# A change to a kernel

A Trainium2 kernel in Tile. Each change is traced through the code before it is run; then its result is given, and at the end why.

## The inputs

From the reference program:

~~~python
D_MODEL = 1024
BATCH = 1
SEQ = 512
DEPTH = 2
RMS_EPS = 1e-6
D_FF = 2816
DN_HEADS = 4
DN_HEAD_DIM = 128
DN_WIDTH = DN_HEADS * DN_HEAD_DIM
DN_CONV = 5
DN_CHUNK = 64
L2_EPS = 1e-6
POOL_WINDOWS = (2, 4, 8, 16)
POOL_GROUPS = len(POOL_WINDOWS)
POOL_GROUP_DIM = 128
POOL_WIDTH = POOL_GROUPS * POOL_GROUP_DIM
DA_CONFIGS = ((128, 1), (512, 4), (2048, 16))
DA_NGROUPS = len(DA_CONFIGS)
DA_HEADS_PER_GROUP = 4
DA_HEAD_DIM = 64
DA_WIDTH = DA_NGROUPS * DA_HEADS_PER_GROUP * DA_HEAD_DIM
DA_OUT = DA_HEADS_PER_GROUP * DA_HEAD_DIM
DA_BLOCK = 64
ROPE_THETA = 10000.0
MASK_VALUE = -1e30
N_BRANCHES = 3
OFF_DN_QKV = 0
OFF_DN_Z = OFF_DN_QKV + 3 * DN_WIDTH
OFF_DN_BETA = OFF_DN_Z + DN_WIDTH
OFF_DN_A = OFF_DN_BETA + 2 * DN_HEADS
OFF_POOL = OFF_DN_A + 2 * DN_HEADS
OFF_DA = OFF_POOL + POOL_WIDTH
N_IN = OFF_DA + 3 * DA_WIDTH
kernel_name = 'hybrid_bidir_deltanet_pool_dilated_encoder'
_drawn_inputs = setup_inputs
def setup_inputs(seed: int = 0) -> dict:
    key = jax.random.key(seed)
    ks = jax.random.split(key, 26)
    f32 = jnp.float32
    Lr, D, F = DEPTH, D_MODEL, D_FF
    def nrm(k_, shape, scale):
        return jax.random.normal(k_, shape, f32) * scale
    def gain(k_, shape):
        return 1.0 + 0.02 * jax.random.normal(k_, shape, f32)
    a_init = jax.random.uniform(ks[8], (Lr, 2, DN_HEADS), f32, 1.0, 16.0)
    dt = jnp.exp(jax.random.uniform(ks[9], (Lr, 2, DN_HEADS), f32, math.log(1e-3), math.log(1e-1)))
    return {
        'x': jax.random.normal(ks[0], (BATCH, SEQ, D), f32),
        'ffn1_norm': gain(ks[1], (Lr, D)),
        'ffn1_w_gate': nrm(ks[2], (Lr, D, F), D ** -0.5),
        'ffn1_w_up': nrm(ks[3], (Lr, D, F), D ** -0.5),
        'ffn1_w_down': nrm(ks[4], (Lr, F, D), F ** -0.5),
        'mix_norm': gain(ks[5], (Lr, D)),
        'w_in': nrm(ks[6], (Lr, D, N_IN), D ** -0.5),
        'dn_conv': nrm(ks[7], (Lr, DN_CONV, 3 * DN_WIDTH), DN_CONV ** -0.5),
        'dn_a_log': jnp.log(a_init),
        'dn_dt_bias': dt + jnp.log(-jnp.expm1(-dt)),
        'dn_out_norm': gain(ks[10], (Lr, DN_HEAD_DIM)),
        'pool_w': nrm(ks[11], (Lr, POOL_GROUPS, POOL_GROUP_DIM, POOL_GROUP_DIM), POOL_GROUP_DIM ** -0.5),
        'pool_scale': gain(ks[12], (Lr, POOL_WIDTH)),
        'w_proj_a': nrm(ks[13], (Lr, DN_WIDTH, D), DN_WIDTH ** -0.5),
        'w_proj_b': nrm(ks[14], (Lr, POOL_WIDTH, D), POOL_WIDTH ** -0.5),
        'w_proj_c': nrm(ks[15], (Lr, DA_OUT, D), DA_OUT ** -0.5),
        'w_gate': nrm(ks[16], (Lr, D, N_BRANCHES * D), D ** -0.5),
        'b_gate': nrm(ks[17], (Lr, N_BRANCHES * D), 0.01),
        'w_out': nrm(ks[18], (Lr, D, D), D ** -0.5),
        'ffn2_norm': gain(ks[19], (Lr, D)),
        'ffn2_w_gate': nrm(ks[20], (Lr, D, F), D ** -0.5),
        'ffn2_w_up': nrm(ks[21], (Lr, D, F), D ** -0.5),
        'ffn2_w_down': nrm(ks[22], (Lr, F, D), F ** -0.5),
        'final_norm': gain(ks[23], (D,)),
    }
def setup_inputs(seed=0):
    import zlib
    import numpy as np
    out = dict(_drawn_inputs(seed))
    spreads = {}
    factors = {'ffn1_norm': 4.369,
     'mix_norm': 3.026,
     'dn_out_norm': 6.707,
     'pool_scale': 4.969,
     'b_gate': 8.0,
     'ffn2_norm': 5.843,
     'final_norm': 2.907}
    for name, (base, spread) in spreads.items():
        noise = np.random.default_rng([zlib.crc32(name.encode()), seed]).standard_normal(out[name].shape)
        drawn = base * np.exp(spread * noise) if base else spread * noise
        out[name] = jnp.asarray(drawn.astype(out[name].dtype))
    for name, factor in factors.items():
        out[name] = (out[name] * factor).astype(out[name].dtype)
    return out
~~~

## The kernel

This version passes the check below. Parts that the changes do not touch are left out, as marked.

~~~python
import math
from contextlib import ExitStack
import numpy as np
import concourse.bass as bass
import concourse.tile as tile
from concourse import mybir
from concourse._compat import with_exitstack
F32 = mybir.dt.float32
F32R = mybir.dt.float32r
AF = mybir.ActivationFunctionType
ALU = mybir.AluOpType
AX = mybir.AxisListType
P = 128
T = 512
D = 1024
NB = D // P
FF = 2816
NF = FF // P
DEPTH = 2
RMS_EPS = 1e-6
L2_EPS = 1e-6
NEG = -1e30
WK = 4
MG = 14
NW = 4
GC = 0
YORD = "10 11 12 13 20 14 21 15 22 16 23 17 24 25 26 27"
OBL = 0
DNORD = ("k0 k1 k2 G0 k3 q0 G1", "v0", "v1 t0 t1 v2 t2 v3 t3 n0 q1 n1 q2 n2 q3 n3")
ORDER = "p0 p1 a0 p2 a1 P a2 m y"
AHEAD = 1000
AHEAD_E = 5000
TW = 544
CONST = {}
_off = 0
for _n, _w in (("triF", 128), ("triB", 128), ("same", 128), ("sel0", 128), ("sel1", 128),
               ("triFs", 128), ("triBs", 128), ("eye64", 64), ("fold", 16), ("MU", 64), ("ML", 64),
               ("m0", 256), ("m1", 128), ("m2", 128), ("icnt", 64)):
    CONST[_n] = (_off, _w)
    _off += _w
NCONST = _off
def make_consts():
    c = np.zeros((P, NCONST), np.float32)
    def put(n, a):
        o, w = CONST[n]
        c[:, o:o + w] = a
    p = np.arange(P)
    same = (p[:, None] // 64 == p[None, :] // 64)
    triF = same & (p[:, None] <= p[None, :])
    triB = same & (p[:, None] >= p[None, :])
    put("triF", triF)
    put("triB", triB)
    put("same", same)
    put("sel0", np.repeat((p < 64)[:, None], P, 1))
# ... lines 55 to 68 left out
    ic = np.zeros((4, 16))
    for g, w in enumerate((2, 4, 8, 16)):
        for s in range(8):
            for col, t in ((s, s), (8 + s, T - 8 + s)):
                ic[g, col] = 1.0 / (min(T, t + w // 2) - max(0, t - w // 2))
    put("icnt", np.repeat(ic.reshape(1, 64), P, 0))
    half = 32
# ... lines 76 to 79 left out
    return c, np.ascontiguousarray(cs)
class _B:
    pass
@with_exitstack
def trunk(ctx: ExitStack, tc: tile.TileContext, A, out, dbg=None, depth=DEPTH, mark=lambda s: None):
    nc = tc.nc
    V, S, G, PE = nc.vector, nc.scalar, nc.gpsimd, nc.tensor
    PSUM = bass.MemoryType.PSUM
    dbg = dbg or {}
    pc = ctx.enter_context(tc.tile_pool(name="pc", bufs=1))
    pw = ctx.enter_context(tc.tile_pool(name="pw", bufs=4))
    pt_ = ctx.enter_context(tc.tile_pool(name="pt", bufs=4))
    pf = ctx.enter_context(tc.tile_pool(name="pf", bufs=4))
    pr = ctx.enter_context(tc.tile_pool(name="pr", bufs=24))
    pmg = ctx.enter_context(tc.tile_pool(name="pmg", bufs=NB))
    psA = ctx.enter_context(tc.tile_pool(name="psA", bufs=3, space=PSUM))
    psM = ctx.enter_context(tc.tile_pool(name="psM", bufs=5, space=PSUM))
    pd = ctx.enter_context(tc.tile_pool(name="pd", bufs=1, space=bass.MemoryType.DRAM))
    uid = [0]
    def nm(s):
        uid[0] += 1
        return f"{s}_{uid[0]}"
    def T5(dt=F32):
        return pt_.tile([P, TW], dt, tag="t", name=nm("t"))
    def tt():
        return T5()[:, 0:T]
    def tf(w=T):
        return pf.tile([P, TW], F32, tag="f", name=nm("f"))[:, 0:w]
    def ring(dt=F32):
        return pr.tile([P, 1024], dt, tag="r", name=nm("r"))
    def mgt():
        return pmg.tile([P, T], F32, tag="mg", name=nm("mg"))
    def bank():
        return psM.tile([P, T], F32, tag="m", name=nm("m"))
    def small(w, tag, bufs=2):
        return pc.tile([P, w], F32, tag=tag, bufs=bufs, name=nm(tag))
    def f32(ap):
        return ap.bitcast(F32)
    def dump(name, ap):
        if name in dbg:
            nc.sync.dma_start(dbg[name], ap)
    def bc(col, n):
        return col.unsqueeze(2).to_broadcast([col.shape[0], col.shape[1], n])
    cst = pc.tile([P, NCONST], F32, name="cst")
    gain = pc.tile([P, (3 * DEPTH + 1) * NB], F32, name="gain")
    eps = pc.tile([P, 2], F32, name="eps")
    V.memset(eps[:, 0:1], RMS_EPS)
    V.memset(eps[:, 1:2], 4.0 * L2_EPS)
    ones = pc.tile([P, 2], F32, name="ones")
    V.memset(ones, 1.0)
    def C(n):
        o, w = CONST[n]
        return cst[:, o:o + w]
    ident = pc.tile([P, P], F32, name="ident")
    xh = [pc.tile([P, T], F32R, name=f"xh{b}") for b in range(NB)]
    xl = [pc.tile([P, T], F32R, name=f"xl{b}") for b in range(NB)]
    ss = pc.tile([P, T], F32, name="ss")
    R = pc.tile([P, T], F32, name="R")
    xd = pd.tile([NB, P, T], F32, name="xd")
    d0 = pd.tile([T, 8], F32, name="d0")
    dW = pd.tile([T, 4], F32, name="dW")
    gd = pd.tile([2 * NB, P, T], F32, name="gd")
    zd = pd.tile([4, P, T], F32, name="zd")
    dG = pd.tile([2, 32, 64], F32, name="dG")
    early = []
    def rawt():
        return pw.tile([P, WK * P], F32, tag="raw", bufs=5, name=nm("raw"))
    def wpair():
        return (pw.tile([P, WK * P], F32R, tag="wh", name=nm("wh")), pw.tile([P, WK * P], F32R, tag="wl", name=nm("wl")))
    def split(raw, h, l):
        S.activation(h, raw, AF.Copy)
        V.tensor_tensor(out=l, in0=raw, in1=f32(h), op=ALU.subtract)
    def wsplit(src, n, dst=None):
        if early:
            return early.pop(0)
        raw = rawt()
        wh, wl = dst or wpair()
        with tc.high_priority(offset=AHEAD):
            nc.sync.dma_start(raw[:, :n], src)
            split(raw[:, :n], wh[:, :n], wl[:, :n])
        return wh, wl
    units = []
    def queue_behind(ins, unit):
        tc.add_manual_dep(ins.ins, unit.name, mybir.DependencyInfo(mybir.DependencyClass.NoSync, mybir.DependencyReason.DATA), reason="issue_after")
    def gemm(src, rhs, m=P):
        nk = len(rhs)
        acc = psA.tile([P, T], F32, tag="acc", name=nm("acc"))
        o = acc[:m, :]
        k = 0
        while k < nk:
            n = min(WK, nk - k)
            wh, wl = wsplit(src[:, k * m:(k + n) * m], n * m)
            for j in range(n):
                h, l = rhs[k + j]
                a, b = wh[:, j * m:(j + 1) * m], wl[:, j * m:(j + 1) * m]
                PE.matmul(o, a, h, start=(k + j == 0), stop=False)
                PE.matmul(o, a, l, start=False, stop=False)
                last = PE.matmul(o, b, h, start=False, stop=(k + j == nk - 1))
            k += n
        units.append(last.ins)
        return acc
    XR = [(xh[b], xl[b]) for b in range(NB)]
    def prep(b, xt, gi, sq=True):
        gc = gain[:, gi * NB + b:gi * NB + b + 1]
        V.tensor_scalar(out=xh[b], in0=xt, scalar1=gc, scalar2=None, op0=ALU.mult)
        V.scalar_tensor_tensor(out=xl[b], in0=xt, scalar=gc, in1=f32(xh[b]), op0=ALU.mult, op1=ALU.subtract)
        if sq:
            square(b, xt)
    def square(b, xt):
        if b == 0:
            S.activation(ss, xt, AF.Square)
        else:
            q = tt()
            S.activation(q, xt, AF.Square)
            (V if b == NB - 1 else G).tensor_tensor(out=ss, in0=ss, in1=q, op=ALU.add)
    def rsqrt_cols(v, n):
        y = small(n, "rs1")
        u = small(n, "rs2")
        S.activation(u, v, AF.Sqrt)
        V.reciprocal(y, u)
        V.scalar_tensor_tensor(out=u, in0=y, scalar=-0.5, in1=y, op0=ALU.mult, op1=ALU.mult)
        V.tensor_tensor(out=u, in0=u, in1=v, op=ALU.mult)
        V.scalar_tensor_tensor(out=y, in0=u, scalar=1.5, in1=y, op0=ALU.add, op1=ALU.mult)
        return y
    def sqrt_table(col):
        S.activation(small(1, "jk"), col, AF.Sqrt, scale=0.0, bias=ones[:, 0:1])
    def norm():
        with tc.high_priority(offset=AHEAD_E):
            V.tensor_copy(R, rms([ss], 0, 4))
    def rms(parts, b0, b1):
        n = b1 - b0
        p = bank()
        for b in range(b0, b1):
            for i, t in enumerate(parts):
                PE.matmul(p[:, b:b + 1], t[:, b * P:(b + 1) * P], ones[:, 0:1], start=(i == 0), stop=(i == len(parts) - 1))
        v = small(4, "nv")[:, 0:n]
        V.tensor_scalar(out=v, in0=p[:, b0:b1], scalar1=1.0 / D, scalar2=RMS_EPS, op0=ALU.mult, op1=ALU.add)
        y = rsqrt_cols(v, n)
        q = bank()
        for b in range(n):
            PE.transpose(q[:, b * P:(b + 1) * P], y[:, b:b + 1].to_broadcast([P, P]), ident)
        return q[:, 0:n * P]
    def ffn(wg, wu, wd, xs, gi, spill):
        act = []
        for f in range(NF):
# ... lines 225 to 228 left out
            u = gemm(wu[f], XR)
            u1 = tt()
            V.tensor_tensor(out=u1, in0=u, in1=R, op=ALU.mult)
            V.tensor_tensor(out=u1, in0=u1, in1=g1, op=ALU.mult)
            a = ring(F32R)
            split(u1, a[:, 0:T], a[:, T:2 * T])
            act.append((a[:, 0:T], a[:, T:2 * T]))
        sqrt_table(g1[:, 0:1])
        mark('down')
        for d in range(NB):
            if gi is None and d == NB - 1:
                return down_last(wd[d], act, xs)
            y = gemm(wd[d], act)
            V.scalar_tensor_tensor(out=xs[d], in0=y, scalar=0.5, in1=xs[d], op0=ALU.mult, op1=ALU.add)
            if gi is None:
                square(d, xs[d])
                gc = gain[:, 3 * DEPTH * NB + d:3 * DEPTH * NB + d + 1]
# ... lines 246 to 250 left out
    def down_last(src, act, xs):
        nk = len(act)
        ws = []
        for k in range(0, nk, WK):
            n = min(WK, nk - k) * P
            if k < 4 * WK:
                ws.append(wsplit(src[:, k * P:k * P + n], n))
            else:
                t = ring(F32R)
                ws.append(wsplit(src[:, k * P:k * P + n], n, (t[:, 0:T], t[:, T:2 * T])))
        d = NB - 1
        H = T // 2
        x = xs[d]
        q = tt()
        gc = gain[:, 3 * DEPTH * NB + d:3 * DEPTH * NB + d + 1]
        for hf in range(2):
            c = slice(hf * H, hf * H + H)
            acc = psA.tile([P, T], F32, tag="acc", name=nm("acc"))
# ... lines 269 to 276 left out
            with tc.high_priority(offset=AHEAD_E):
                V.scalar_tensor_tensor(out=x[:, c], in0=acc[:, 0:H], scalar=0.5, in1=x[:, c], op0=ALU.mult, op1=ALU.add)
                S.activation(q[:, c], x[:, c], AF.Square)
                S.activation(x[:, c], x[:, c], AF.Copy, scale=gc)
                r = rms([ss, q], 2 * hf, 2 * hf + 2)
                for b2 in range(0, NB, 2):
# ... lines 283 to 297 left out
        S.activation(th, a, AF.Tanh, scale=0.5)
        V.scalar_tensor_tensor(out=a if dst is None else dst, in0=th, scalar=1.0, in1=a, op0=ALU.add, op1=ALU.mult)
        return a
    def deltanet(l, W):
        X = _B()
        X.late = []
        cw = pc.tile([P, 60], F32, tag="cw", bufs=1, name=nm("cw"))
# ... lines 305 to 308 left out
        raw = rawt()
        wh = pw.tile([P, WK * P], F32R, tag="wh", name=nm("wh"))
# ... lines 311 to 316 left out
        pba = psA.tile([P, T], F32, tag="acc", name=nm("acc"))
# ... lines 318 to 321 left out
        V.tensor_tensor(out=ba[:32, :], in0=pba[:32, :], in1=R[:32, :], op=ALU.mult)
# ... lines 323 to 331 left out
        V.tensor_scalar(out=beta, in0=beta, scalar1=0.5, scalar2=0.5, op0=ALU.mult, op1=ALU.add)
        y = small(32, "sp1", 1)
        y3 = y.rearrange("p (e b) -> p e b", b=4)
        V.tensor_tensor(out=y3, in0=bv[:, 8:16, :], in1=bc(ad[:, 8:16], 4), op=ALU.add)
        e = small(32, "sp2", 1)
        V.scalar_tensor_tensor(out=e, in0=y, scalar=-1.0, in1=y, op0=ALU.mult, op1=ALU.min)
# ... lines 338 to 340 left out
        V.tensor_scalar(out=u, in0=e, scalar1=1.0, scalar2=None, op0=ALU.add)
        S.activation(ln, u, AF.Ln)
        c1 = small(32, "sp5", 1)
        V.scalar_tensor_tensor(out=c1, in0=u, scalar=1.0, in1=e, op0=ALU.subtract, op1=ALU.subtract)
        V.reciprocal(u, u)
        V.tensor_tensor(out=c1, in0=c1, in1=u, op=ALU.mult)
        V.tensor_tensor(out=ln, in0=ln, in1=c1, op=ALU.subtract)
        V.scalar_tensor_tensor(out=y, in0=y, scalar=0.0, in1=ln, op0=ALU.max, op1=ALU.add)
# ... lines 349 to 351 left out
        V.scalar_tensor_tensor(out=g.rearrange("p (e b) -> p e b", b=4), in0=y3, scalar=-1.0, in1=bc(ea, 4), op0=ALU.mult, op1=ALU.mult)
# ... lines 353 to 366 left out
        V.tensor_tensor(out=ge[:, 128:160], in0=pg[:, 128:160], in1=gc, op=ALU.subtract)
# ... lines 368 to 376 left out
        E = []
# ... lines 378 to 398 left out
        U = [None] * 4
        def head(ts, h):
            return ts[h // 2][:, (h % 2) * T:(h % 2 + 1) * T]
        def keys(h):
            mark('k')
            conv(gemm(W[h], XR), cw[:, h * 5:h * 5 + 5], head(kT, h))
        def gram(hf):
            mark('KK')
            pk = pkk[hf] = bank()
            for n in range(8):
                for e_ in range(2):
                    o = n // 4 * T + (2 * (n % 4) + e_) * 64
                    kc = kT[hf][:, o:o + 64]
                    PE.matmul(pk[64 * e_:64 * e_ + 64, n * 64:n * 64 + 64], kc, kc, start=True, stop=True)
            dg = tt().rearrange("p (n c) -> p n c", c=64)
            V.tensor_tensor(out=dg, in0=pk.rearrange("p (n c) -> p n c", c=64), in1=C("eye64").unsqueeze(1).to_broadcast([P, 8, 64]), op=ALU.mult)
            V.tensor_reduce(out=kv[:, 8 * hf:8 * hf + 8], in_=dg, axis=AX.X, op=ALU.add)
        def queries(h):
            mark('q')
            conv(gemm(W[8 + h], XR), cw[:, (8 + h) * 5:(8 + h) * 5 + 5], head(qT, h))
        def qnorm(h):
            mark('qn')
            pq = bank()
            for b in range(4):
                PE.transpose(pq[:, b * P:(b + 1) * P], head(qT, h)[:, b * P:(b + 1) * P], ident)
            for b in range(4):
                S.activation(pq[:, b * P:(b + 1) * P], pq[:, b * P:(b + 1) * P], AF.Square, accum_out=qv[:, 4 * h + b:4 * h + b + 1])
        def values(h):
            mark('v')
            vs[h] = conv(gemm(W[4 + h], XR), cw[:, (4 + h) * 5:(4 + h) * 5 + 5], None)
        def vrows(h):
            mark('vt')
            pv = bank()
            for b in range(4):
                PE.transpose(pv[:, b * P:(b + 1) * P], vs[h][:, b * P:(b + 1) * P], ident)
            u = U[h] = ring()
            for di in range(2):
                V.tensor_tensor(out=u[:, di * T:(di + 1) * T].rearrange("p (b v) -> p b v", b=4),
                                in0=pv.rearrange("p (b v) -> p b v", b=4),
                                in1=bc(vsc[:, 16 * di + 4 * h:16 * di + 4 * h + 4], P), op=ALU.mult)
        for tok in DNORD[0].split():
            {"k": keys, "G": gram, "q": queries, "n": qnorm, "v": values}[tok[0]](int(tok[1]))
        mark('kcols')
        V.tensor_scalar(out=kv, in0=kv, scalar1=4 * L2_EPS, scalar2=None, op0=ALU.add)
# ... lines 443 to 446 left out
        V.tensor_tensor(out=irk, in0=kv, in1=rk, op=ALU.mult)
        Dc = small(32, "Dc", 1)
        V.tensor_tensor(out=Dc[:, 0:16], in0=beta[:, 0:16], in1=rk2, op=ALU.mult)
        V.tensor_tensor(out=Dc[:, 16:32], in0=beta[:, 16:32], in1=rk2, op=ALU.mult)
        nDb = small(16, "nDb", 1)
        V.tensor_scalar(out=nDb, in0=Dc[:, 16:32], scalar1=-1.0, scalar2=None, op0=ALU.mult)
        kwc = small(16, "kwc", 1)
        V.tensor_tensor(out=kwc, in0=Dc[:, 0:16], in1=eG[:, 0:16], op=ALU.mult)
        vsc = small(32, "vsc", 1)
        V.tensor_tensor(out=vsc[:, 0:16], in0=beta[:, 0:16], in1=rk, op=ALU.mult)
        V.tensor_scalar(out=vsc[:, 0:16], in0=vsc[:, 0:16], scalar1=0.5, scalar2=None, op0=ALU.mult)
        V.tensor_scalar(out=vsc[:, 16:32], in0=irk, scalar1=0.5, scalar2=None, op0=ALU.mult)
# ... lines 459 to 462 left out
        for tok in DNORD[1].split():
# ... lines 464 to 474 left out
        for tok in DNORD[2].split():
            {"v": values, "t": vrows, "q": queries, "n": qnorm}[tok[0]](int(tok[1]))
        V.tensor_scalar(out=qv, in0=qv, scalar1=4 * L2_EPS, scalar2=None, op0=ALU.add)
        def kTc(h, c):
            o = (h % 2) * T + c * 64
            return kT[h // 2][:, o:o + 64]
# ... lines 481 to 495 left out
        X_ = ring()
# ... lines 497 to 500 left out
        for j in range(31):
            tm = pc.tile([P, 256], F32, tag="tm", bufs=1, name=nm("tm"))
# ... lines 503 to 511 left out
        M = [[ring(), ring()], [ring(), ring()]]
# ... lines 513 to 547 left out
        def Mt(di, h, b):
            o = ((h % 2) * 4 + b) * P
            return M[di][h // 2][:, o:o + P]
# ... lines 551 to 563 left out
        KD, WQ = [], []
# ... lines 565 to 592 left out
        ST = ring()
# ... lines 594 to 614 left out
        for s in range(8):
            for di in range(2):
# ... lines 617 to 620 left out
                if s > 0:
# ... lines 622 to 635 left out
                    for h in range(4):
                        i = 16 * di + 4 * h + b
                        S.activation(od_[r0:r0 + 64, h * P:(h + 1) * P], p1[r1:r1 + 64, h * P:(h + 1) * P], AF.Copy, scale=eGs[r1:r1 + 64, i:i + 1])
                    if not first:
                        G.tensor_tensor(out=oS[b][r0:r0 + 64, :], in0=oS[b][r0:r0 + 64, :], in1=od_[r0:r0 + 64, :], op=ALU.add)
                if s < 7:
                    p2 = bank()
                    for h in range(4):
                        PE.matmul(p2[:, h * P:(h + 1) * P], KD[h][r0:r0 + 64, di * T + b * P:di * T + (b + 1) * P],
                                  U[h][r0:r0 + 64, di * T + b * P:di * T + (b + 1) * P], start=True, stop=True)
                    if s == 0:
                        V.tensor_copy(Sd, p2)
                    else:
                        for h in range(4):
                            i = 16 * di + 4 * h + b
                            V.scalar_tensor_tensor(out=Sd[:, h * P:(h + 1) * P], in0=Sd[:, h * P:(h + 1) * P], scalar=gl[e_][:, i:i + 1],
                                                   in1=p2[:, h * P:(h + 1) * P], op0=ALU.mult, op1=ALU.add)
                done[b] = done.get(b, 0) + 1
                if done[b] == 4:
                    ready.append((s, b))
            while ready and (s == 7 or ready[0][0] + OBL < s):
                out_block(ready.pop(0)[1])
        dump("oS", oS2[0])
        X.oS, X.ocol, X.qv = oS, ocol, qv
        return X
    def dn_out(X, l):
        v = small(16, "ov", 1)
        V.tensor_scalar(out=v, in0=X.qv, scalar1=P * RMS_EPS, scalar2=None, op0=ALU.mult)
        V.scalar_tensor_tensor(out=v, in0=X.ocol, scalar=1.0 / P, in1=v, op0=ALU.mult, op1=ALU.add)
        rs = rsqrt_cols(v, 16)
        on = small(1, "on", 1)
        nc.sync.dma_start(on, A["onorm"][l])
        V.tensor_scalar(out=on, in0=on, scalar1=0.5, scalar2=None, op0=ALU.mult)
        for b in range(4):
            V.tensor_tensor(out=X.oS[b].rearrange("p (h v) -> p h v", h=4), in0=X.oS[b].rearrange("p (h v) -> p h v", h=4),
                            in1=bc(rs[:, b:16:4], P), op=ALU.mult)
        YA = []
        for h in range(4):
            p = bank()
            for b in range(4):
                PE.transpose(p[:, b * P:(b + 1) * P], X.oS[b][:, h * P:(h + 1) * P], ident)
            y = tt()
            nc.scalar.dma_start(y, zd[h])
            V.scalar_tensor_tensor(out=y, in0=p, scalar=on[:, 0:1], in1=y, op0=ALU.mult, op1=ALU.mult)
            r = ring(F32R)
            split(y, r[:, 0:T], r[:, T:2 * T])
            YA.append((r[:, 0:T], r[:, T:2 * T]))
            dump(f"ya{h}", y)
        return YA
    def rope(acc, dst, g, cs):
        raw, rot = tf(), tf()
        with tc.high_priority(offset=AHEAD_E):
            S.activation(raw, acc, AF.Copy)
        for a in range(2):
            nc.scalar.dma_start(rot[64 * a:64 * a + 32, :], raw[64 * a + 32:64 * a + 64, :])
            nc.scalar.dma_start(rot[64 * a + 32:64 * a + 64, :], raw[64 * a:64 * a + 32, :])
        view = (lambda z: z) if g == 0 else (lambda z: z.rearrange("p (m r) -> p m r", r=4))
        dv = dst if g == 0 else dst.rearrange("p (r m) -> p m r", r=4)
        with tc.high_priority(offset=AHEAD_E):
# ... lines 695 to 697 left out
    def attention(l, W):
        cs = ring()
        nc.sync.dma_start(cs, A["cs"])
        V.tensor_tensor(out=cs.rearrange("p (a t) -> p a t", a=2), in0=cs.rearrange("p (a t) -> p a t", a=2),
                        in1=R.unsqueeze(1).to_broadcast([P, 2, T]), op=ALU.mult)
        st = small(96, "st", 1)
        OG = {}
        qkv = {}
        def project(g):
            mark(f'da{g}')
            q, k = ring(), ring()
            for o, t in enumerate((q, k)):
                for hp in range(2):
                    acc = gemm(W[6 * g + 2 * o + hp], XR)
                    rope(acc, t[:, hp * T:(hp + 1) * T], g, cs)
            vt = ring()
            vx = T5() if g == 0 else None
            for hp in range(2):
                acc = gemm(W[6 * g + 4 + hp], XR)
                vf = tf()
                with tc.high_priority(offset=AHEAD_E):
                    V.tensor_tensor(out=vf, in0=acc, in1=R, op=ALU.mult)
                p = bank()
                if g == 0:
                    p2 = bank()
                    PE.transpose(p[:64, 0:P], vf[:, 0:64], ident)
                    for s in range(1, 4):
                        PE.transpose(p[:, s * P:(s + 1) * P], vf[:, s * P - 64:s * P + 64], ident)
                    PE.transpose(p2[:64, 0:P], vf[:, 448:512], ident)
                    S.activation(vx[:64, hp * P:(hp + 1) * P], p2[:64, 0:P], AF.Copy)
                    S.activation(vt[:64, hp * P:(hp + 1) * P], p[:64, 0:P], AF.Copy)
                    o3 = vt.rearrange("p (s c) -> p s c", c=256)[:, 1:4, hp * P:(hp + 1) * P]
                    S.activation(o3, p[:, P:T].rearrange("p (s c) -> p s c", c=P), AF.Copy)
                else:
                    for r in range(4):
                        PE.transpose(p[:, r * P:(r + 1) * P], vf[:, r:T:4], ident)
                    o3 = vt.rearrange("p (s c) -> p s c", c=256)[:, :, hp * P:(hp + 1) * P]
                    S.activation(o3, p.rearrange("p (s c) -> p s c", c=P), AF.Copy)
            qkv[g] = (q, k, vt, vx)
        def attend(g):
            q, k, vt, vx = qkv[g]
            mark(f'att{g}')
            og = ring()
            kw = 256 if g == 0 else P
            for ip in (0, 2):
                po = bank()
                batches = []
                for tiles_ in ([(ip,), (ip + 1,)] if g == 0 else [(ip, ip + 1)]):
                    for par in range(2):
                        batches.append([(i, h) for i in tiles_ for h in (par, par + 2)])
                for ent in batches:
                    ne = len(ent)
                    i0, par = ent[0]
                    lo = 64 if (g == 0 and i0 == 0) else 0
                    hi = 192 if (g == 0 and i0 == 3) else kw
                    hb = 64 * par
                    pS = bank()
                    for x, (i, h) in enumerate(ent):
                        ho = (h // 2) * T
                        k0 = 128 * i - 64 if g == 0 else 128 * i
                        PE.matmul(pS[:, x * kw + lo:x * kw + hi], q[hb:hb + 64, ho + i * P:ho + (i + 1) * P],
                                  k[hb:hb + 64, ho + k0 + lo:ho + k0 + hi], start=True, stop=True)
                    sm, pe = tt(), tt()
                    s3 = sm.rearrange("p (e k) -> p e k", e=ne)[:, :, lo:hi]
                    mk = C("m%d" % g)[:, lo:hi].unsqueeze(1).to_broadcast([P, ne, hi - lo])
                    V.tensor_tensor(out=s3, in0=pS.rearrange("p (e k) -> p e k", e=ne)[:, :, lo:hi], in1=mk, op=ALU.add)
                    c0 = g * 32 + i0 * 8
                    mv = st[:, c0:c0 + 8 * (ne // 2)].rearrange("p (i x) -> p i x", x=8)[:, :, par:4:2]
                    V.tensor_reduce(out=mv, in_=s3.rearrange("p (i e) k -> p i e k", e=2), axis=AX.X, op=ALU.max)
                    nb = small(4, "nbt", 4)
                    V.tensor_scalar(out=nb[:, 0:ne].rearrange("p (i x) -> p i x", x=2), in0=mv, scalar1=-0.125, scalar2=None, op0=ALU.mult)
                    for x, (i, h) in enumerate(ent):
                        cd = g * 32 + i * 8 + 4 + h
                        S.activation(sm[:, x * kw + lo:x * kw + hi], sm[:, x * kw + lo:x * kw + hi], AF.Exp, bias=nb[:, x:x + 1], scale=0.125,
                                     accum_out=st[:, cd:cd + 1])
                    pT = bank()
                    ks = []
                    for x, (i, h) in enumerate(ent):
                        for s in range(kw // P):
                            a, b_ = max(lo, s * P), min(hi, s * P + P)
                            PE.transpose(pT[:b_ - a, len(ks) * P:(len(ks) + 1) * P], sm[:, x * kw + a:x * kw + b_], ident)
                            ks.append((i, h, s, b_ - a))
                    if all(n == P for _, _, _, n in ks):
                        V.tensor_copy(pe, pT)
                    else:
                        for y, (i, h, s, n) in enumerate(ks):
                            V.tensor_copy(pe[:n, y * P:(y + 1) * P], pT[:n, y * P:(y + 1) * P])
                    for y, (i, h, s, n) in enumerate(ks):
                        t_ = i + s
                        vv = vx[:n, h * 64:h * 64 + 64] if t_ == 4 else vt[:n, t_ * 256 + h * 64:t_ * 256 + h * 64 + 64]
                        o_ = (i - ip) * 256 + h * 64
                        PE.matmul(po[:, o_:o_ + 64], pe[:n, y * P:(y + 1) * P], vv, start=(s == 0), stop=(s == kw // P - 1))
                S.activation(og[:, ip * 256:(ip + 2) * 256], po, AF.Copy)
            OG[g] = og
            if g == 0:
                nc.sync.dma_start(d0.rearrange("(b p) s -> p b s", p=P), st[:, 0:32].rearrange("p (b s) -> p b s", s=8))
        def merge():
            mark('merge')
            s0 = small(32, "s0", 1)
            nc.sync.dma_start(s0.rearrange("p (r s) -> p r s", s=8), d0.rearrange("(m r) s -> m r s", r=4))
            sv = [s0.rearrange("p (i s) -> p i s", s=8)] + [st[:, 32 * g:32 * g + 32].rearrange("p (i s) -> p i s", s=8) for g in (1, 2)]
            mx = small(16, "mx", 1)
            m3 = mx.rearrange("p (i h) -> p i h", h=4)
            V.tensor_tensor(out=m3, in0=sv[0][:, :, 0:4], in1=sv[1][:, :, 0:4], op=ALU.max)
            V.tensor_tensor(out=m3, in0=m3, in1=sv[2][:, :, 0:4], op=ALU.max)
            we = small(48, "we", 1)
            for g in range(3):
                V.tensor_tensor(out=we[:, 16 * g:16 * g + 16].rearrange("p (i h) -> p i h", h=4), in0=sv[g][:, :, 0:4], in1=m3, op=ALU.subtract)
            S.activation(we, we, AF.Exp, scale=0.125)
            zz = small(48, "zz", 1)
            for g in range(3):
                V.tensor_tensor(out=zz[:, 16 * g:16 * g + 16].rearrange("p (i h) -> p i h", h=4),
                                in0=we[:, 16 * g:16 * g + 16].rearrange("p (i h) -> p i h", h=4), in1=sv[g][:, :, 4:8], op=ALU.mult)
            V.tensor_tensor(out=zz[:, 0:16], in0=zz[:, 0:16], in1=zz[:, 16:32], op=ALU.add)
            V.tensor_tensor(out=zz[:, 0:16], in0=zz[:, 0:16], in1=zz[:, 32:48], op=ALU.add)
            V.reciprocal(zz[:, 0:16], zz[:, 0:16])
            V.tensor_tensor(out=we.rearrange("p (g x) -> p g x", g=3), in0=we.rearrange("p (g x) -> p g x", g=3),
                            in1=zz[:, 0:16].unsqueeze(1).to_broadcast([P, 3, 16]), op=ALU.mult)
            nc.sync.dma_start(dW.rearrange("(m r) h -> m r h", r=4), we[:, 0:16].rearrange("p (r h) -> p r h", h=4))
            w0 = small(16, "w0", 1)
            nc.sync.dma_start(w0.rearrange("p (b h) -> p b h", h=4), dW.rearrange("(b p) h -> p b h", p=P))
            ycr = ring()
            yc = [ycr[:, 0:T], ycr[:, T:2 * T]]
            for g in (1, 2, 0):
                wcol = w0 if g == 0 else we[:, 16 * g:16 * g + 16]
                V.tensor_tensor(out=OG[g].rearrange("p (x d) -> p x d", d=64), in0=OG[g].rearrange("p (x d) -> p x d", d=64),
                                in1=bc(wcol, 64), op=ALU.mult)
                for f in range(2):
                    p = bank()
                    for i in range(4):
                        PE.transpose(p[:, i * P:(i + 1) * P], OG[g][:, i * 256 + f * P:i * 256 + (f + 1) * P], ident)
                    if g == 0:
                        V.tensor_tensor(out=yc[f], in0=p, in1=yc[f], op=ALU.add)
                        continue
                    yv = yc[f].rearrange("p (m r) -> p r m", r=4)
                    pv = p.rearrange("p (r m) -> p r m", r=4)
                    if g == 1:
                        S.activation(yv, pv, AF.Copy)
                    else:
                        V.tensor_tensor(out=yv, in0=pv, in1=yv, op=ALU.add)
            YC = []
            for f in range(2):
                dump(f"yc{f}", yc[f])
                r = ring(F32R)
                split(yc[f], r[:, 0:T], r[:, T:2 * T])
                YC.append((r[:, 0:T], r[:, T:2 * T]))
            return YC
        return project, attend, merge
    def pooling(l, W):
        pw2 = tt()
        nc.sync.dma_start(pw2, A["poolw"][l])
        psc = small(4, "psc", 1)
        nc.sync.dma_start(psc, A["pscale"][l])
        YB = []
        for g, win in enumerate((2, 4, 8, 16)):
            acc = gemm(W[g], XR)
            u = tf(TW)
            with tc.high_priority(offset=AHEAD_E):
                V.memset(u[:, 0:16], 0.0)
                V.memset(u[:, 16 + T:TW], 0.0)
                V.tensor_tensor(out=u[:, 16:16 + T], in0=acc, in1=R, op=ALU.mult)
            cur, hw = u, 0
            step = 1
            lo, hi = 0, TW
            while step < win:
                nx = T5()
                if step == 1:
                    lo, hi = lo + 1, hi
                    V.tensor_tensor(out=nx[:, lo:hi], in0=cur[:, lo - 1:hi - 1], in1=cur[:, lo:hi], op=ALU.add)
                else:
                    s = step // 2
                    lo, hi = lo + s, hi - s
                    V.tensor_tensor(out=nx[:, lo:hi], in0=cur[:, lo - s:hi - s], in1=cur[:, lo + s:hi + s], op=ALU.add)
                cur = nx
                step *= 2
            ic = C("icnt")[:, g * 16:g * 16 + 16]
            ed = small(16, "ed")
            for c0, t0 in ((0, 0), (8, T - 8)):
                V.tensor_tensor(out=ed[:, c0:c0 + 8], in0=cur[:, 16 + t0:24 + t0], in1=ic[:, c0:c0 + 8], op=ALU.mult)
                V.tensor_tensor(out=ed[:, c0:c0 + 8], in0=ed[:, c0:c0 + 8], in1=u[:, 16 + t0:24 + t0], op=ALU.subtract)
            o = u[:, 16:16 + T]
            V.scalar_tensor_tensor(out=o, in0=cur[:, 16:16 + T], scalar=1.0 / win, in1=o, op0=ALU.mult, op1=ALU.subtract)
            V.tensor_copy(o[:, 0:8], ed[:, 0:8])
            V.tensor_copy(o[:, T - 8:T], ed[:, 8:16])
            p = bank()
            PE.matmul(p, pw2[:, g * P:(g + 1) * P], o, start=True, stop=True)
            r = ring(F32R)
            S.activation(r[:, 0:T], p, AF.Copy, scale=psc[:, g:g + 1])
            V.scalar_tensor_tensor(out=r[:, T:2 * T], in0=p, scalar=psc[:, g:g + 1], in1=f32(r[:, 0:T]), op0=ALU.mult, op1=ALU.subtract)
            YB.append((r[:, 0:T], r[:, T:2 * T]))
        return YB
    def mixer(l, gi):
        W = A["win"][l]
        hb = pc.tile([P, 24], F32, tag="hb", bufs=1, name=nm("hb"))
        nc.sync.dma_start(hb, A["bgate"][l])
        V.tensor_scalar(out=hb, in0=hb, scalar1=0.5, scalar2=None, op0=ALU.mult)
        def gate(br, d, t):
            acc = gemm(A["wgt"][l][br * NB + d], XR)
            with tc.high_priority(offset=AHEAD_E):
                V.tensor_tensor(out=t, in0=acc, in1=R, op=ALU.mult)
            S.activation(t, t, AF.Tanh, scale=0.5, bias=hb[:, br * NB + d:br * NB + d + 1])
        mark('dn')
        X = deltanet(l, W)
        mark('gates_a')
        u0 = len(units)
        mg = []
        for d in range(NB):
            t = mgt()
            gate(0, d, t)
            mg.append(t)
        mark('gates_bc')
        for br in (1, 2):
            for d in range(NB if br == 1 else GC):
                t = tf()
                gate(br, d, t)
                nc.scalar.dma_start(gd[(br - 1) * NB + d], t)
        if MG is not None:
            queue_behind(X.late[0], units[u0 + MG])
        mark('z')
        for h in range(4):
            acc = gemm(W[12 + h], XR)
            z = tf()
            with tc.high_priority(offset=AHEAD_E):
                V.tensor_tensor(out=z, in0=acc, in1=R, op=ALU.mult)
            th = tf()
            S.activation(th, z, AF.Tanh, scale=0.5)
            V.scalar_tensor_tensor(out=z, in0=th, scalar=1.0, in1=z, op0=ALU.add, op1=ALU.mult)
            nc.scalar.dma_start(zd[h], z)
        mark('dnout')
        YA = dn_out(X, l)
        mark('att')
        project, attend, merge = attention(l, W[20:38])
        for tok in ORDER.split():
            if tok[0] == "p":
                project(int(tok[1]))
            elif tok[0] == "a":
                attend(int(tok[1]))
            elif tok == "P":
                mark('pool')
                YB = pooling(l, W[16:20])
            elif tok == "m":
                YC = merge()
            else:
                for d in range(NB):
                    mark('ya')
                    y = gemm(A["wpa"][l][d], YA)
                    V.scalar_tensor_tensor(out=mg[d], in0=mg[d], scalar=1.0, in1=y, op0=ALU.add, op1=ALU.mult)
        for br, d in [(int(c[0]), int(c[1])) for c in YORD.split()]:
            yy, wp = ((YB, "wpb"), (YC, "wpc"))[br - 1]
            t = tf()
            if br == 2 and d >= GC:
                gate(2, d, t)
            else:
                nc.scalar.dma_start(t, gd[(br - 1) * NB + d])
            mark(f'y{br}')
            y = gemm(A[wp][l][d], yy)
            V.scalar_tensor_tensor(out=t, in0=t, scalar=1.0, in1=y, op0=ALU.add, op1=ALU.mult)
            G.tensor_tensor(out=mg[d], in0=mg[d], in1=t, op=ALU.add)
        mark('wo')
        MR = []
        for d in range(NB):
            r = ring(F32R)
            split(mg[d], r[:, 0:T], r[:, T:2 * T])
            MR.append((r[:, 0:T], r[:, T:2 * T]))
        xs = []
        for d in range(NB):
# ... lines 964 to 967 left out
            prep(d, x, gi)
            xs.append(x)
        return xs
    xs = [mgt() for _ in range(NB)]
    V.memset(R, 0.0)
    wb = bank()
    for _ in range(NW):
        PE.matmul(wb[:, 0:256], R[:, 0:P], R[:, 0:256], start=True, stop=True)
    half = WK * P
    first = [A[n][0, 0][:, c * half:(c + 1) * half] for n in ("f1g", "f1u") for c in (0, 1)]
    raws = [rawt() for _ in first]
    early += [wpair() for _ in first]
    with tc.high_priority(offset=AHEAD):
        sqrt_table(ones[:, 1:2])
        nc.sync.dma_start(gain, A["gain"])
        for k, j in (("w", 0), ("x", 0), ("x", 1), ("x", 2), ("x", 3), ("w", 2), ("x", 4), ("w", 1), ("x", 5), ("x", 6), ("x", 7), ("w", 3)):
            if k == "w":
                nc.sync.dma_start(raws[j], first[j])
                split(raws[j], *early[j])
                continue
            nc.sync.dma_start(xs[j], A["x"][j])
            gc = gain[:, j:j + 1]
            S.activation(xh[j], xs[j], AF.Copy, scale=gc)
            V.scalar_tensor_tensor(out=xl[j], in0=xs[j], scalar=gc, in1=f32(xh[j]), op0=ALU.mult, op1=ALU.subtract)
            q = ss if j == 0 else tt()
            if j == 0:
                G.tensor_tensor(out=q, in0=xs[j], in1=xs[j], op=ALU.mult)
            else:
                S.activation(q, xs[j], AF.Square)
            if j == 6:
                last_q = q
            elif j == 7:
                V.tensor_tensor(out=q, in0=q, in1=last_q, op=ALU.add)
                V.tensor_tensor(out=ss, in0=ss, in1=q, op=ALU.add)
            elif j > 0:
                G.tensor_tensor(out=ss, in0=ss, in1=q, op=ALU.add)
        nc.sync.dma_start(ident, A["ident"])
    nc.sync.dma_start(cst, A["cst"])
    for l in range(depth):
        norm()
        mark('ffn1')
        ffn(A["f1g"][l], A["f1u"][l], A["f1d"][l], xs, 3 * l + 1, True)
        norm()
        xs = mixer(l, 3 * l + 2)
# ... lines 1012 to 1015 left out
def layout(inp):
    i = {k: np.asarray(v) for k, v in inp.items()}
    L = DEPTH
    o = {}
    def tiles(w, cols=P):
        w = np.asarray(w)
        k, n = w.shape[-2] // P, w.shape[-1] // cols
        w = w.reshape(L, k, P, n, cols).transpose(0, 3, 2, 1, 4)
        return np.ascontiguousarray(w).reshape(L, n, P, k * cols)
# ... lines 1025 to 1052 left out
def kernel(**inputs):
# ... lines 1054 to 1057 left out
    for name, a in layout(inputs).items():
        a = np.ascontiguousarray(a)
        arrays[f"in_{name}_dram"] = a
        aps[name] = nc.dram_tensor(f"in_{name}_dram", a.shape, mybir.dt.from_np(a.dtype), kind="ExternalInput").ap()
    out = nc.dram_tensor("out_0_dram", (NB, P, T), F32, kind="ExternalOutput").ap()
# ... lines 1063 to 1068 left out
~~~

## The check

Each version is built for the chip and then run in the instruction-level simulator with its race detector on. The run must end, and the outputs must be finite and agree with the reference within bounds. A version can fail by a data race, a semaphore race, a deadlock, NaN or inf, wrong values, a read of memory that it has not written, or a refusal by the build. The simulator fills memory that was never written with NaN and refuses most reads of bytes that still belong to an earlier tile. Tile gives a tile its slot at its first write; tiles of one tag take their slots in the order in which the code first writes them, while other ready work may be reordered; a deadlock over slots is found when the kernel is built. The race detector takes semaphore waits and drains, with what follows from them, as order. Queue order serves between TensorE's matmuls and transposes, except in the row-tile case below; on another engine it does not order a compute instruction's write after an earlier compute instruction's read, whatever the distance. It also counts as data races, when nothing orders them, two engines on one PSUM bank and 32-partition quadrant, reads included; two matmuls from different row tiles of one tiling mode into one bank and quadrant; and two Pool instructions in which different Q7 cores both read or both write the same 16 partitions, the cores being counted from each operand's start partition. A wait on an engine's compute instruction covers its earlier compute instructions. Most reads of SBUF or PSUM bytes last written under another tensor's name are refused, padding included.

## Change 1, to the kernel above

~~~diff
--- before.py
+++ after.py
@@ -27,7 +27,8 @@
 YORD = "10 11 12 13 20 14 21 15 22 16 23 17 24 25 26 27"
 OBL = 0
 DNORD = ("k0 k1 k2 G0 k3 q0 G1", "v0", "v1 t0 t1 v2 t2 v3 t3 n0 q1 n1 q2 n2 q3 n3")
-ORDER = "p0 p1 a0 p2 a1 P a2 m y"
+ORDER = "p0 a0/6 p1 p2 D a1/4 P D a2/4 y D m"
+ALAG = 2
 AHEAD = 1000
 AHEAD_E = 5000
 TW = 544
@@ -159,6 +160,13 @@
             split(raw[:, :n], wh[:, :n], wl[:, :n])
         return wh, wl
     units = []
+    side, pace = [], [0, 0]
+    def step():
+        if side:
+            pace[0] += 1
+            if pace[0] >= pace[1]:
+                pace[0] = 0
+                side.pop(0)()
     def queue_behind(ins, unit):
         tc.add_manual_dep(ins.ins, unit.name, mybir.DependencyInfo(mybir.DependencyClass.NoSync, mybir.DependencyReason.DATA), reason="issue_after")
     def gemm(src, rhs, m=P):
@@ -173,8 +181,11 @@
                 h, l = rhs[k + j]
                 a, b = wh[:, j * m:(j + 1) * m], wl[:, j * m:(j + 1) * m]
                 PE.matmul(o, a, h, start=(k + j == 0), stop=False)
+                step()
                 PE.matmul(o, a, l, start=False, stop=False)
+                step()
                 last = PE.matmul(o, b, h, start=False, stop=(k + j == nk - 1))
+                step()
             k += n
         units.append(last.ins)
         return acc
@@ -736,61 +747,77 @@
             qkv[g] = (q, k, vt, vx)
         def attend(g):
             q, k, vt, vx = qkv[g]
-            mark(f'att{g}')
-            og = ring()
+            og = OG[g] = ring()
             kw = 256 if g == 0 else P
+            B = []
             for ip in (0, 2):
-                po = bank()
-                batches = []
                 for tiles_ in ([(ip,), (ip + 1,)] if g == 0 else [(ip, ip + 1)]):
                     for par in range(2):
-                        batches.append([(i, h) for i in tiles_ for h in (par, par + 2)])
-                for ent in batches:
-                    ne = len(ent)
-                    i0, par = ent[0]
-                    lo = 64 if (g == 0 and i0 == 0) else 0
-                    hi = 192 if (g == 0 and i0 == 3) else kw
-                    hb = 64 * par
-                    pS = bank()
-                    for x, (i, h) in enumerate(ent):
-                        ho = (h // 2) * T
-                        k0 = 128 * i - 64 if g == 0 else 128 * i
-                        PE.matmul(pS[:, x * kw + lo:x * kw + hi], q[hb:hb + 64, ho + i * P:ho + (i + 1) * P],
-                                  k[hb:hb + 64, ho + k0 + lo:ho + k0 + hi], start=True, stop=True)
-                    sm, pe = tt(), tt()
-                    s3 = sm.rearrange("p (e k) -> p e k", e=ne)[:, :, lo:hi]
-                    mk = C("m%d" % g)[:, lo:hi].unsqueeze(1).to_broadcast([P, ne, hi - lo])
-                    V.tensor_tensor(out=s3, in0=pS.rearrange("p (e k) -> p e k", e=ne)[:, :, lo:hi], in1=mk, op=ALU.add)
-                    c0 = g * 32 + i0 * 8
-                    mv = st[:, c0:c0 + 8 * (ne // 2)].rearrange("p (i x) -> p i x", x=8)[:, :, par:4:2]
-                    V.tensor_reduce(out=mv, in_=s3.rearrange("p (i e) k -> p i e k", e=2), axis=AX.X, op=ALU.max)
-                    nb = small(4, "nbt", 4)
-                    V.tensor_scalar(out=nb[:, 0:ne].rearrange("p (i x) -> p i x", x=2), in0=mv, scalar1=-0.125, scalar2=None, op0=ALU.mult)
-                    for x, (i, h) in enumerate(ent):
-                        cd = g * 32 + i * 8 + 4 + h
-                        S.activation(sm[:, x * kw + lo:x * kw + hi], sm[:, x * kw + lo:x * kw + hi], AF.Exp, bias=nb[:, x:x + 1], scale=0.125,
-                                     accum_out=st[:, cd:cd + 1])
-                    pT = bank()
-                    ks = []
-                    for x, (i, h) in enumerate(ent):
-                        for s in range(kw // P):
-                            a, b_ = max(lo, s * P), min(hi, s * P + P)
-                            PE.transpose(pT[:b_ - a, len(ks) * P:(len(ks) + 1) * P], sm[:, x * kw + a:x * kw + b_], ident)
-                            ks.append((i, h, s, b_ - a))
-                    if all(n == P for _, _, _, n in ks):
-                        V.tensor_copy(pe, pT)
-                    else:
-                        for y, (i, h, s, n) in enumerate(ks):
-                            V.tensor_copy(pe[:n, y * P:(y + 1) * P], pT[:n, y * P:(y + 1) * P])
-                    for y, (i, h, s, n) in enumerate(ks):
-                        t_ = i + s
-                        vv = vx[:n, h * 64:h * 64 + 64] if t_ == 4 else vt[:n, t_ * 256 + h * 64:t_ * 256 + h * 64 + 64]
-                        o_ = (i - ip) * 256 + h * 64
-                        PE.matmul(po[:, o_:o_ + 64], pe[:n, y * P:(y + 1) * P], vv, start=(s == 0), stop=(s == kw // P - 1))
-                S.activation(og[:, ip * 256:(ip + 2) * 256], po, AF.Copy)
-            OG[g] = og
-            if g == 0:
-                nc.sync.dma_start(d0.rearrange("(b p) s -> p b s", p=P), st[:, 0:32].rearrange("p (b s) -> p b s", s=8))
+                        b = _B()
+                        b.ip, b.par, b.ent = ip, par, [(i, h) for i in tiles_ for h in (par, par + 2)]
+                        b.lo = 64 if (g == 0 and tiles_[0] == 0) else 0
+                        b.hi = 192 if (g == 0 and tiles_[0] == 3) else kw
+                        B.append(b)
+            po = {}
+            def scores(b):
+                mark(f'att{g}')
+                ne, lo, hi, hb = len(b.ent), b.lo, b.hi, 64 * b.par
+                pS = bank()
+                for x, (i, h) in enumerate(b.ent):
+                    ho = (h // 2) * T
+                    k0 = 128 * i - 64 if g == 0 else 128 * i
+                    PE.matmul(pS[:, x * kw + lo:x * kw + hi], q[hb:hb + 64, ho + i * P:ho + (i + 1) * P],
+                              k[hb:hb + 64, ho + k0 + lo:ho + k0 + hi], start=True, stop=True)
+                sm = b.sm = tt()
+                s3 = sm.rearrange("p (e k) -> p e k", e=ne)[:, :, lo:hi]
+                mk = C("m%d" % g)[:, lo:hi].unsqueeze(1).to_broadcast([P, ne, hi - lo])
+                V.tensor_tensor(out=s3, in0=pS.rearrange("p (e k) -> p e k", e=ne)[:, :, lo:hi], in1=mk, op=ALU.add)
+                c0 = g * 32 + b.ent[0][0] * 8
+                mv = st[:, c0:c0 + 8 * (ne // 2)].rearrange("p (i x) -> p i x", x=8)[:, :, b.par:4:2]
+                V.tensor_reduce(out=mv, in_=s3.rearrange("p (i e) k -> p i e k", e=2), axis=AX.X, op=ALU.max)
+                nb = small(4, "nbt", 4)
+                V.tensor_scalar(out=nb[:, 0:ne].rearrange("p (i x) -> p i x", x=2), in0=mv, scalar1=-0.125, scalar2=None, op0=ALU.mult)
+                for x, (i, h) in enumerate(b.ent):
+                    cd = g * 32 + i * 8 + 4 + h
+                    S.activation(sm[:, x * kw + lo:x * kw + hi], sm[:, x * kw + lo:x * kw + hi], AF.Exp, bias=nb[:, x:x + 1], scale=0.125,
+                                 accum_out=st[:, cd:cd + 1])
+            def turn(b):
+                mark(f'att{g}')
+                pT = bank()
+                pe = b.pe = tt()
+                b.ks = []
+                for x, (i, h) in enumerate(b.ent):
+                    for s in range(kw // P):
+                        a, b_ = max(b.lo, s * P), min(b.hi, s * P + P)
+                        PE.transpose(pT[:b_ - a, len(b.ks) * P:(len(b.ks) + 1) * P], b.sm[:, x * kw + a:x * kw + b_], ident)
+                        b.ks.append((i, h, s, b_ - a))
+                if all(n == P for _, _, _, n in b.ks):
+                    V.tensor_copy(pe, pT)
+                else:
+                    for y, (i, h, s, n) in enumerate(b.ks):
+                        V.tensor_copy(pe[:n, y * P:(y + 1) * P], pT[:n, y * P:(y + 1) * P])
+            def weigh(b, y):
+                mark(f'att{g}')
+                if b.ip not in po:
+                    po[b.ip] = bank()
+                i, h, s, n = b.ks[y]
+                t_ = i + s
+                vv = vx[:n, h * 64:h * 64 + 64] if t_ == 4 else vt[:n, t_ * 256 + h * 64:t_ * 256 + h * 64 + 64]
+                o_ = (i - b.ip) * 256 + h * 64
+                PE.matmul(po[b.ip][:, o_:o_ + 64], b.pe[:n, y * P:(y + 1) * P], vv, start=(s == 0), stop=(s == kw // P - 1))
+                if y == 3 and b is [c for c in B if c.ip == b.ip][-1]:
+                    S.activation(og[:, b.ip * 256:(b.ip + 2) * 256], po[b.ip], AF.Copy)
+                    if g == 0 and b.ip == 2:
+                        nc.sync.dma_start(d0.rearrange("(b p) s -> p b s", p=P), st[:, 0:32].rearrange("p (b s) -> p b s", s=8))
+            steps = []
+            for j in range(len(B) + ALAG):
+                if j < len(B):
+                    steps.append(lambda b=B[j]: scores(b))
+                if j >= ALAG:
+                    b = B[j - ALAG]
+                    steps.insert(len(steps) - (j < len(B)), lambda b=b: turn(b))
+                    steps += [lambda b=b, y=y: weigh(b, y) for y in range(4)]
+            return steps
         def merge():
             mark('merge')
             s0 = small(32, "s0", 1)
@@ -931,7 +958,11 @@
             if tok[0] == "p":
                 project(int(tok[1]))
             elif tok[0] == "a":
-                attend(int(tok[1]))
+                side.extend(attend(int(tok[1])))
+                pace[:] = [0, int(tok[3:])]
+            elif tok == "D":
+                while side:
+                    side.pop(0)()
             elif tok == "P":
                 mark('pool')
                 YB = pooling(l, W[16:20])
~~~

### Trace

1. The hunks, in order.
- `ORDER` becomes "p0 a0/6 p1 p2 D a1/4 P D a2/4 y D m"; `ALAG = 2` is new.
- `side`, `pace`, `step()`: after every `pace[1]` calls one queued closure is traced.
- - `gemm` calls `step()` after each matmul, with its `acc` group (pool psA, 3 slots) open until the last one.
- `attend` returns closures `scores`, `turn`, `weigh`; touches tags "t" (4 slots: `sm`, `pe`), "m" (5 banks: `pS`, `pT`, `po`), "r" (24 slots: `og`), "nbt", `st`, `d0`.
- `mixer`: "a" queues the closures, "D" drains them.

2. The step list for g=0, 8 batches. At j=2 `steps.insert(len(steps) - 1, turn)` puts T0 before S2; at j=8, 9 `(j < len(B))` is 0 and the insert appends. The order is S0 S1, T0 S2 W0×4, T1 S3 W1×4, ..., T5 S7 W5×4, T6 W6×4, T7 W7×4: 48 closures. For g=1, 2 there are 4 batches and 24 closures. `b.ks` has 2×2 entries for g=0 and 4×1 otherwise, so `range(4)` fits. Defaults `b=b, y=y` bind correctly. Every turn follows its scores and precedes its weighs.

3. Pacing. A gemm on `XR` has 8×3 = 24 calls. p1 and p2 hold 12 gemms, 288 calls, at pace 6 exactly 48 closures. Pooling has 4 gemms, 96 calls, at pace 4 all 24 closures: closures 1-6 fall in gemm g=0, 7-12 in g=1, 13-18 in g=2, 19-24 in g=3. "y" has 8 gemms of 4×3 = 12 calls, 96 calls, again 24 closures.

4. Does interleaving break accumulation? The Trainium skill, "PSUM — Partial Sum Buffer", states that a first matmul clears the written-bits of its own bank only. `acc` lies in psA, the side matmuls in psM, so `acc` is untouched. In `po` for g=0 the weighs run y=0 (s=0, start), y=1 (s=1, stop), y=2 (next head, start), y=3: each group closes before the next start in that bank. Intervening starts hit other banks. `po` columns: ip=0 covers i∈{0,1}, h∈0..3, all 512 columns before the copy at the last batch with y=3. No fault here.

5. Tag "t" in the a0 phase. Writes in order: sm0, sm1, pe0, sm2, pe1, sm3, ... From the 5th on, a write needs the release of a tile, with 4 slots. pe1 (5th) can take the slot of sm0, released by T0's transposes. By sm3 (6th), pe0 is released too, by W0, and sm1 by T1, traced just before. `vx = T5() if g == 0` also carries tag "t", written in p0 and read only when `t_ == 4`, that is i=3, s=1, batches 6 and 7. It holds one slot throughout, leaving 3. Recount: sm0, sm1, pe0 fill them; sm2 needs sm0, whose readers are T0's transposes, needing only a bank: free. After W0: sm1, sm2 live. T1: pe1 takes the third; sm1 is released; sm3 takes it; W1 frees pe1. Steady state peaks at 3 plus `vx` = 4. It fits. The end of `rope` is left out, so any "t" use there is not counted.

6. Tag "t" in the a1 phase, with pooling. `vx` is released by W7 of g=0. `pw2 = tt()` is written at the head of `pooling` and read by `PE.matmul(p, pw2[:, g * P:...], o, ...)` for every g up to 3, so it holds one slot to the end. Three remain. Gemm g=0 traces S0, S1, T0, S2, W0 y=0, W0 y=1. Writes: pw2, sm0, sm1, pe0, then sm2 in the slot of sm0. Live after that gemm: pw2, sm1, pe0, sm2, four of four.

7. Next in code comes pooling g=0, win=2: `nx = T5()` and `V.tensor_tensor(out=nx[:, lo:hi], ...)`, call it nxA. It needs a slot. Which release can happen without nxA? pe0 is released after W0 y=2, 3, traced inside gemm g=1. Those matmuls depend on pe0, `vt` and `po[0]`, all present, not on nxA. Since other ready work may be reordered, they can issue and free pe0; nxA takes it. nxA is released by the `ed` ops and the `scalar_tensor_tensor`, which need no "t" slot. This trip closes.

8. Gemm g=1 traces closures 7-12: W0 y=2, 3, T1, S3, W1 y=0, 1. Writes: pe1, then sm3. pe1 takes nxA's slot or sm1's (T1's transposes release sm1 once `pT` has a bank); sm3 takes the other. Live: pw2, sm2, pe1, sm3. Pooling g=1, win=4, writes two tiles: nxB at step=1 and nxC at step=2, and `V.tensor_tensor(out=nx, in0=cur..., in1=cur...)` reads nxB while first writing nxC, so both need slots together. pe1 is freed by W1 y=2, 3 when pulled ahead, giving nxB. For nxC one of pw2, sm2, sm3 must go. sm2 is released by T2's transposes into a new `pT` of tag "m".

9. Can T2's transposes run before nxC? Tiles of one tag are first written in code order. Tag "m" order: ... pT1, pS3, then pooling's `p = bank()` for g=1, then in gemm g=2 (closures 13-18: W1 y=2, 3, T2, W2 y=0..2) pT2 and `po[2]`. So pT2 is first written after `p` of g=1. That `p` is written by `PE.matmul(p, pw2[...], o, ...)`, which reads `o`, written by `V.scalar_tensor_tensor(out=o, in0=cur[:, 16:16 + T], ...)` with `cur` = nxC. Hence nxC needs a slot; sm2 needs pT2; pT2 follows `p`; `p` needs nxC. sm3 waits on pT3, later still. pw2 is read by that same `p` matmul and later ones. nxB is read by the write of nxC itself. All four slots (pw2, sm2, sm3, nxB) wait on nxC: a cycle, independent of schedule.

10. Check of step 7 against the same rule: W0 y=2, 3 write `po[0]`, first written at closure 5, before pooling's `p`, so no order blocks them. The same holds for W1 y=2, 3, both ip=0. The batches for g=1 are (ip0,par0), (ip0,par1), (ip2,par0), (ip2,par1), confirming this. The cycle first arises at win=4.

11. Remaining places. Tag "m" in the a0 phase: `po` held, plus pS, pT, and `p` of `project` for g=1, 2, each released by its own copy: within 5. Tag "r": cs, YA 4, nine qkv tiles, three `og`, YB 4 give at most 21, fewer after releases; under 24. `merge` now runs last; `st`, `d0` and `OG` are all written before it, and "y" needs only `YA` and `mg`. `mark` accepts any string. No new operand type or engine appears, and no pool grows.

12. Weighing. Accumulation, indices and first reads close. The slot cycle on tags "t" and "m" at pooling win=4 in layer 0 is certain given the per-tag first-write order, and a deadlock over slots is found at build, before any run. The forecast is a deadlock.

Verdict before the run: it deadlocks (chance of passing: 7 in 100).

### Result

The version deadlocked.

~~~text
DeadlockException: Deadlock detected!
Tile hb_2714_13742 (needed by I-13743, InstDMACopy from kernel.py::919) is waiting for a slot of tag 'hb' of pool 'pc' (bufs=1); all of that tag's slots are held by hb_562_2924.
Tile psc_3422_17416 (needed by I-17417, InstDMACopy from kernel.py::877) is waiting for a slot of tag 'psc' of pool 'pc' (bufs=1); all of that tag's slots are held by psc_1270_6598.
Tile mg_1560_7920 (needed by I-7921, InstDMACopy from kernel.py::996) is waiting for a slot of tag 'mg' of pool 'pmg' (bufs=8); all of that tag's slots are held by mg_869_4672, mg_877_4712, mg_885_4752, mg_893_4792, mg_901_4832, mg_909_4872, mg_917_4912, mg_925_4952.
Tile f_1421_7295 (needed by I-7296, InstDMACopy from kernel.py::982) is waiting for a slot of tag 'f' of pool 'pf' (bufs=4); all of that tag's slots are held by f_1307_6770, f_1323_6842, f_1339_6915, f_1416_7272.
Tile t_1309_6776 (needed by I-6777, InstTensorTensor from kernel.py::897) is waiting for a slot of tag 't' of pool 'pt' (bufs=4); all of that tag's slots are held by t_1269_6596, t_1287_6669, t_1305_6751, t_1308_6774.
Tile wh_1439_7367 (needed by I-7370, InstActivation from kernel.py::151) is waiting for a slot of tag 'wh' of pool 'pw' (bufs=4); all of that tag's slots are held by wh_1419_7276, wh_1424_7299, wh_1429_7322, wh_1434_7345.
Tile acc_1432_7343 (needed by I-7350, InstMatmult from kernel.py::183) is waiting for a slot of tag 'acc' of pool 'psA' (bufs=3); all of that tag's slots are held by acc_1417_7274, acc_1422_7297, acc_1427_7320.
Tile raw_1458_7462 (needed by I-7465, InstDMACopy from kernel.py::159) is waiting for a slot of tag 'raw' of pool 'pw' (bufs=5); all of that tag's slots are held by raw_1438_7366, raw_1441_7384, raw_1445_7405, raw_1450_7422, raw_1455_7444.
If the tiles on a line above must be live at the same time, raise bufs= for their tag or give some of them another tag.
  line 1094, in kernel: with tile.TileContext(nc) as tc:
~~~

## Trying a fix

Step 9 found this cycle: `t_1309` is the second `nx` at win=4, and the holders `t_1269`, `t_1287`, `t_1305`, `t_1308` fit pw2, sm2, sm3 and nxB. The pooling chain needs slots outside the four that the side closures fill; tag "f" has them.

~~~diff
--- before.py
+++ after.py
@@ -888,5 +888,5 @@
             lo, hi = 0, TW
             while step < win:
-                nx = T5()
+                nx = tf(TW)
                 if step == 1:
                     lo, hi = lo + 1, hi
~~~

Tag "t" then holds `pw2` plus at most three side tiles, four of four. Tag "f" holds `u`, `cur` and `nx`, three of four, and the closures take none of it. Traced order thus fits both tags, and no pool grows. The shape and type stay the same. What remains is a second fault hidden until now: the interleaved attention in pooling or in "y", a left-out line, or a race the detector has not yet reached. Chance of passing: 88 in 100.

The patched version passed the check.

The run confirms that with `nx` in tag "f" the build orders every slot, and that the result passes the check; it was not run on a chip. The patch cures the fault and keeps the interleaving. It takes up to two more "f" slots while the chain runs. In "the four that the side closures fill", two of those slots, `t_1269` and `t_1308`, were pooling's own.

## Why change 1 failed

The rule that decides the case is the check's: tiles of one tag are first written in code order, and a deadlock over slots is found when the kernel is built. The message prints no line for tag "m"; that edge follows from this rule and the printed code.

In the kernel before the change `attend(1)` was traced whole before `pooling`, so no reader of its `sm` or `pe` stood behind `p`.

On a chip. The build stops while the instructions are being ordered, so no program exists and nothing reaches a chip.

The trace in hindsight. Step 9 decided it: the holders and the waiter in the message fit the tiles it names.

Step 5 left the unprinted end of `rope` uncounted. The result settles this: t_1305 holds a slot, so under the per-tag write order every earlier "t" tile, those of the a0 phase included, got one. It also bears out step 7, since the win=2 `nx` precedes t_1305.

The trace named no second fault, and the patched version showed none.

To carry over. When deferred steps of one stage are traced inside another stage's gemms, count each shared pool tag at the host stage's peak, including tiles held throughout such as `pw2` and chains that need two tiles at once. Then check, for every held tile, whether it can be freed without the waiting tile. One way it cannot is that the instruction that would free it first writes a tile that comes, in its tag's code order, after one that depends on the waiting tile. There is a deadlock only if no held tile can be freed.
